# A change to a kernel

A Trainium2 kernel in raw Bass. Each change is traced through the code before it is run; then its result is given, and at the end why.

## The inputs

From the reference program:

~~~python
D_MODEL = 1024
BATCH = 1
SEQ = 256
DEPTH = 2
ATTN_HEADS = 8
ATTN_HEAD_DIM = 64
ATTN_WIDTH = ATTN_HEADS * ATTN_HEAD_DIM
IDX_HEADS = 4
IDX_HEAD_DIM = 64
MAX_TOPK = 256
Q_BLOCK = 128
HGRN_HEADS = 4
HGRN_KEY_DIM = 128
HGRN_VAL_DIM = 128
HGRN_F_WIDTH = HGRN_HEADS * HGRN_KEY_DIM
HGRN_WIDTH = HGRN_HEADS * HGRN_VAL_DIM
HGRN_CHUNK = 64
D_FF = -(-8 * D_MODEL // (3 * 256)) * 256
ROPE_THETA = 10000.0
EPS = 1e-6
IN_WIDTHS = (ATTN_WIDTH, ATTN_WIDTH, ATTN_WIDTH,
             IDX_HEADS * IDX_HEAD_DIM, IDX_HEAD_DIM, IDX_HEADS,
             HGRN_F_WIDTH, HGRN_F_WIDTH, HGRN_WIDTH, HGRN_WIDTH,
             D_MODEL, D_MODEL)
D_IN = sum(IN_WIDTHS)
DEPTH_2 = 1
D_MIX = D_MODEL
ATTN_WIDTH_2 = D_MIX // 2
HEAD_DIM = 64
N_HEADS = ATTN_WIDTH_2 // HEAD_DIM
CONV_WIDTH = D_MIX - ATTN_WIDTH_2
CONV_GROUPS = CONV_WIDTH // HEAD_DIM
CONV_K = 31
D_IN_2 = 3 * ATTN_WIDTH_2 + N_HEADS + 2 * CONV_WIDTH
D_FF_2 = int(math.ceil((8 * D_MODEL / 3) / 256) * 256)
def setup_inputs(seed=0):
    out = dict(first_inputs(seed))
    for name, value in second_inputs(seed + 1).items():
        if name != "x":
            out[name + "_2"] = value
    return out
def setup_inputs(seed=0):
    import zlib
    import numpy as np
    out = dict(_drawn_inputs(seed))
    spreads = {}
    factors = {'norm_mix': 4.07,
     'norm_ffn': 4.4,
     'q_norm': 8.0,
     'k_norm': 8.0,
     'hgrn_norm': 8.0,
     'hgrn_lower_bound': 6.234,
     'conv_b_2': 64.0,
     'conv_ln_g_2': 37.312,
     'conv_ln_b_2': 200.0,
     'mix_pre_g_2': 13.019,
     'mix_post_g_2': 34.224,
     'ffn_pre_g_2': 27.312,
     'ffn_post_g_2': 36.6,
     'ada_b_2': 4.0}
    for name, (base, spread) in spreads.items():
        noise = np.random.default_rng([zlib.crc32(name.encode()), seed]).standard_normal(out[name].shape)
        drawn = base * np.exp(spread * noise) if base else spread * noise
        out[name] = __import__('jax').numpy.asarray(drawn.astype(out[name].dtype))
    for name, factor in factors.items():
        out[name] = (out[name] * factor).astype(out[name].dtype)
    return out
~~~

## The kernel

This version passes the check below. Parts that the changes do not touch are left out, as marked.

~~~python
import math
from contextlib import ExitStack
import numpy as np
import concourse.bass as bass
from concourse import mybir
F32 = mybir.dt.float32
F32R = mybir.dt.float32r
I32 = mybir.dt.int32
U8 = mybir.dt.uint8
ALU = mybir.AluOpType
ACT = mybir.ActivationFunctionType
AX = mybir.AxisListType.X
P = 128
D = 1024
T = 256
NT = T // P
KC = D // P
DH = 64
H = 8
IH = 4
TOPK = 64
RH = 4
# ... lines 23 to 25 left out
CONV_K = 31
SCALE = DH ** -0.5
# ... lines 28 to 34 left out
UC = 256
# ... lines 36 to 77 left out
UNITS = plan_units()
U0 = {b: min(n for n, u in enumerate(UNITS) if u[1] == b) for b in range(3)}
UOUT = {b: min(n for n, u in enumerate(UNITS) if u[0] in ("out", "tout") and u[1] == b) for b in range(3)}
# ... lines 81 to 96 left out
NTH_NORM = {1: 0, 3: 1, 4: 2, 5: 3}
# ... lines 98 to 109 left out
    count, bank, last, out, free_at = {"act": 0, "dve": 0, "gu": 0}, 0, {}, [], []
# ... lines 111 to 134 left out
BANKS, MOD_FREE = plan_banks()
def build(nc, a, out):
    base = (nc.sbuf_base + 31) // 32 * 32
    def at(name, shape, dt, off_kb):
        return nc.alloc_sbuf_tensor_at(name, shape, dt, offset=base + int(off_kb * 1024))[:]
# ... lines 140 to 142 left out
    xT = at("xT", [P, KC, T], F32, 96)
    hh = at("h_hi", [P, KC, T], F32R, 104)
    hl = at("h_lo", [P, KC, T], F32R, 112)
    hn = at("h_norm", [P, KC, T], F32, 120)
    rel = at("rel", [P, IH, T], F32, 120)
    ytm = at("y_tm", [P, NT, 512], F32, 120)
    scr = at("scratch", [P, RH, T], F32, 124)
# ... lines 150 to 183 left out
    prT = at("probsT", [P, H, NT, P], F32, 167)
# ... lines 185 to 187 left out
    ya_h = at("ya_hi", [P, 4, T], F32R, 175)
    ya_l = at("ya_lo", [P, 4, T], F32R, 179)
# ... lines 190 to 208 left out
    cv = at("conv_acc", [P, 4, T], F32, 188)
    diag = [at(f"conv_diagonal{j}", [P, P], F32, (194, 155, 148, 124)[j // 8] + 0.5 * (j % 8)) for j in range(CONV_K)]
    yc_h = at("conv_out_hi", [P, 4, T], F32R, 148)
    yc_l = at("conv_out_lo", [P, 4, T], F32R, 155)
    sgate = at("conv_gate", [P, 2, T], F32, 192)
    lfa = at("f_abs", [8, T], F32, 152)
# ... lines 215 to 221 stand in the diff
    gain_diag = at("gain_diagonal", [P, KC, P], F32, 160)
    top = [base + 199 * 1024]
    def small(name, shape, dt=F32):
        t = nc.alloc_sbuf_tensor_at(name, shape, dt, offset=top[0])[:]
# ... lines 226 to 231 left out
    ones = small("ones", [P, P])
# ... lines 233 to 243 left out
    den = small("row_sum", [P, NT, H])
    cact = small("c_act", [P, KC])
    mod = small("mod", [P, 6, KC])
    gain = small("gain2", [P, 4, KC])
# ... lines 248 to 252 left out
    ident = con[:, 0:P]
# ... lines 254 to 260 left out
    A = [nc.alloc_psum_tensor(f"steps{i}", [P, 512], F32)[:] for i in range(4)]
    sem = nc.alloc_semaphore
    class Event:
        def __init__(self, name, n=1):
            self.sem, self.n, self.seen = sem(name), n, 0
        def at(self, b, i=0):
            return self.sem, b * self.n + i + 1
        def upto(self, b):
            return self.sem, (b + 1) * self.n
# ... lines 270 to 272 left out
        def step(self):
            self.count += 1
            self.last = (self.sem, self.count)
            return self.sem, 1
        def mark(self, event):
            event.seen += 1
            self.last = (event.sem, event.seen)
            return event.sem, 1
# ... lines 281 to 286 left out
    evac = {"act": sem("evac_by_act"), "dve": sem("evac_by_dve")}
# ... lines 288 to 291 left out
    n_sq, n_ms, n_rs, n_hn, n_hi, n_lo = (Event(n, k) for n, k in (
# ... lines 293 to 301 left out
    x_turned, x_set, o_sq2, o_rs2 = Event("x_turned", 4), Event("x_tm_set", 4), Event("out_squares", 4), Event("out_rstd", 2)
# ... lines 303 to 306 left out
    evac["mod"] = ada_read.sem
# ... lines 308 to 314 left out
    a_lg, a_mx, a_ex, a_pt, a_pte, a_pv, a_y, a_yt, a_hi, a_lo = (Event(n, k) for n, k in (
        ("logits", 8), ("row_max_set", 2), ("probs_set", 2), ("probs_transposed", 6), ("probsT_set", 6),
        ("attended", 2), ("y_scaled", 2), ("y_transposed", 2), ("ya_hi_set", 2), ("ya_lo_set", 2)))
    r_k, r_m, r_lv, r_o, r_sq, r_var, r_rs, r_y, r_hi, r_lo, r_free, r_copy = (
        Event(n, k) for n, k in (
# ... lines 320 to 322 left out
    k_long, k_pack = Event("keys_decayed", 6), Event("keys_packed", 7)
    flip_set = Event("reversed_ident_set")
    r_back, r_back_set = Event("values_turned_back"), Event("values_reversed")
    r_diag, m_half = Event("diagonals_taken", 2), Event("merge_half", 2)
# ... lines 327 to 339 stand in the diff
        return UNITS[m][2]
    def unit(b, name):
        return next(m for m, u in enumerate(UNITS) if u[1] == b and u[2] == name and u[0] in ("tm", "tw", "fm"))
    def ncols(m):
# ... lines 344 to 346 left out
    def bank(m, i=0):
        return S[BANKS[m][0][i]]
    def evacuated(m):
        return evac[evac_engine(UNITS[m])], BANKS[m][2]
# ... lines 351 to 356 stand in the diff
        c = (h // 2) % 2
        return B[h % 2 + 2 * (h // 4)][:, T * c:T * c + T]
    def level_bank(i):
        return A[LEVEL_BANK[i]].rearrange("p (c q) -> p c q", c=RH)
# ... lines 361 to 367 left out
    def load_ada(sp, i):
        b, j = i // ADA_LAYER, i % ADA_LAYER
        if j == 0:
            sp.wait_ge(unit_done, UOUT[b])
# ... lines 372 to 376 left out
    def load(sp, m):
# ... lines 378 to 381 left out
        if kind == "merge":
            half = slot.rearrange("p (k n) -> p k n", n=UC)
            sp.dma_start(half[:, 0:4, :], block_cols(a["w_proj_attn"], b, c, w)).then_inc(done, 16)
            sp.dma_start(half[:, 4:8, :], block_cols(a["w_proj_hgrn"], b, c, w)).then_inc(done, 16)
# ... lines 386 to 419 left out
    def _(pe):
# ... lines 421 to 455 left out
        def stream(count, before=None, between=None):
            for _ in range(count):
# ... lines 458 to 467 left out
                for e, c in BANKS[m][1]:
                    pe.wait_ge(evac[e], c)
# ... lines 470 to 488 left out
                elif kind == "tw":
                    k0 = 0 if first_half(UNITS[m]) else 4
                    for t, k in in_order(NT, 4):
# ... lines 492 to 495 left out
                        pe.matmul(dst, h_l[:, k0 + k, ts], hi[:, k, :], start=False, stop=False)
                        mm = pe.matmul(dst, h_h[:, k0 + k, ts], lo[:, k, :], start=False, stop=k0 + k == KC - 1)
                elif kind == "merge":
                    for half in range(2):
                        mm = merge_half(m, half)
                elif kind == "down" and b == 2:
                    pe.wait_ge(*f_lo.at(b, name))
# ... lines 503 to 509 stand in the diff
                    g_h, g_l = gu_h[name % 2], gu_l[name % 2]
                    pe.wait_ge(*f_lo.at(b, name))
                    for n in range(KC):
                        for k in range(2):
                            ws = (slice(None), k, slice(P * n, P * n + P))
                            mm = three(A[n // 2][:, T * (n % 2):T * (n % 2) + T], hi[ws], lo[ws], g_h[:, k, :],
# ... lines 516 to 531 left out
        def half_unit(n):
            m = cur[0]
            if n == 0:
                pe.wait_ge(*lo_at(m))
                for e, c in BANKS[m][1]:
                    pe.wait_ge(evac[e], c)
# ... lines 538 to 545 left out
        def modulation(b, g):
            if g == 0:
                pe.wait_ge(*ones_rounded.at(b))
                pe.wait_ge(evac[MOD_FREE[b][0]], MOD_FREE[b][1])
# ... lines 550 to 567 left out
        def normed(ni, pairs=range(4)):
            return {2 * j: [n_lo.at(NTH_NORM[ni], j)] for j in pairs}
# ... lines 570 to 578 left out
        def attend(b, qt, free):
            n_s = P * (qt + 1)
            qs = slice(P * qt, P * qt + P)
            B = A
            for x in free:
                pe.wait_ge(*x)
            for n, h in enumerate(HEAD_ORDER):
                if (b, qt, n) == (2, 1, 4):
                    yield
                    pe.wait_ge(*a_lo.at(2, 0))
# ... lines 589 to 596 left out
            yield
            pe.wait_ge(*a_ex.at(b, qt))
            n_t = 0
            for h in range(H):
                for s in range(qt + 1):
                    mm = pe.transpose(B[n_t // 4][:, P * (n_t % 4):P * (n_t % 4) + P], pr[:, h, P * s:P * s + P], ident)
                    n_t += 1
# ... lines 604 to 609 stand in the diff
                    pe.wait_ge(*a_pte.at(b, (0, 2)[qt] + h // (4 // (qt + 1))))
                for s in range(qt + 1):
                    mm = pe.matmul(pv[:, DH * h:DH * h + DH], prT[:, h, s, :], v[:, s, DH * h:DH * h + DH],
                                   start=s == 0, stop=s == qt)
            mm.then_inc(a_pv.sem, 1)
            yield
# ... lines 616 to 621 left out
        def last_chunk():
            for e, c in BANKS[UOUT[2] + 3][1]:
                pe.wait_ge(evac[e], c)
# ... lines 625 to 632 left out
            yield
        def gain_rows(i):
            pe.wait_ge(*g_diag.at(i))
            if i == 0:
                pe.wait_ge(*x_set.at(0, 2))
            for c in range(KC):
                mm = pe.matmul(row_bank[i][c // 4][:, P * (c % 4):P * (c % 4) + P], ones, gain_diag[:, c, :], start=True, stop=True)
# ... lines 640 to 652 stand in the diff
            pe.wait_ge(*x_norm.at(0, half))
            pe.wait_ge(*x_scaled.at(0, half))
            for k in range(4 * half, 4 * half + 4):
                for t in range(NT):
                    mm = pe.transpose(A[k // 2][:, T * (k % 2) + P * t:T * (k % 2) + P * t + P],
                                      xn[:, 2 * t + half, P * (k % 4):P * (k % 4) + P], ident)
                if k % 2:
                    mm.then_inc(h_turned.sem, 1)
        def high_parts_first():
# ... lines 662 to 664 left out
            for e, c in BANKS[m][1]:
                pe.wait_ge(evac[e], c)
            hi = wh[m % SPL].rearrange("p (k n) -> p k n", k=KC)
            lo = wl[m % SPL].rearrange("p (k n) -> p k n", k=KC)
            for j in range(4):
                pairs = [(n, k) for n in range(2) for k in (2 * j, 2 * j + 1)]
                pe.wait_ge(*n_hi.at(NTH_NORM[5], j))
# ... lines 672 to 675 left out
                pe.wait_ge(*n_lo.at(NTH_NORM[5], j))
# ... lines 677 to 680 left out
        def feed_forward(b):
            if b == 2:
# ... lines 683 to 686 left out
                pe.wait_ge(*g_set.upto(1))
# ... lines 688 to 692 left out
            pe.wait_ge(*n_rs.at(2 * b + 1))
# ... lines 694 to 719 left out
        def mixer(b):
# ... lines 721 to 767 left out
            second = attend(b, 1, [a_lo.at(b, 0)])
# ... lines 769 to 778 left out
            pe.wait_ge(*a_lo.at(b, 1))
# ... lines 780 to 783 left out
            for i in range(8):
# ... lines 785 to 788 left out
                if i == 2 or i == 6:
                    pe.wait_ge(*(r_diag.upto(b) if i == 2 else r_free.at(b, 2)))
# ... lines 791 to 803 left out
                if i == 1:
                    pe.wait_ge(*r_diag.upto(b))
                    pe.wait_ge(*evacuated(unit(b, "hi1")))
                    pe.wait_ge(*flip_set.at(b))
                    pe.matmul(A[0][:, :], flip, v[:, 1, :], start=True, stop=True).then_inc(r_back.sem, 1)
            stream(1)
            pe.wait_ge(*r_free.upto(b))
            pe.wait_ge(*r_copy.upto(b))
# ... lines 812 to 825 left out
            stream(1, {2 * j: [g_lo.at(b, j)] for j in range(4)})
            stream(3)
            feed_forward(b)
        pe.wait_ge(*ones_set.at(0))
        mixer(0)
        mixer(1)
        pe.wait_ge(*sh_lo.at(0))
# ... lines 833 to 840 stand in the diff
        next(first)
        stream(1)
        next(first)
        stream(1)
        next(second)
        pe.wait_ge(*evacuated(unit(2, "v1")))
        next(first)
        next(taps)
        next(first)
        next(taps)
        next(second)
# ... lines 852 to 869 stand in the diff
        gain_rows(0)
        stream(2)
        gain_rows(1)
        feed_forward(2)
    @block.scalar
    def _(act):
        lane = Lane("act_lane")
# ... lines 877 to 881 left out
        def f(out_, in_, func, **kw):
            return act.activation(out_, in_, func, **kw)
        def split(m):
# ... lines 885 to 890 left out
            f(wh[m % SPL][:, 0:n], raw[m % RAW][:, 0:n], ACT.Copy).then_inc(split_hi, 1)
        def step():
            cur[0] += 1
        def split_ahead():
            split(cur[0] - 1 + SPL)
# ... lines 896 to 908 left out
        def rstd(dst, src, n, ev_in, ev_out, load=True):
# ... lines 910 to 912 left out
            f(dst, src, ACT.Ln, scale=1.0 / n, bias=eps[0:dst.shape[0], :]).then_inc(*lane.step())
            act.wait_ge(*lane.last)
            f(dst, dst, ACT.Exp, scale=-0.5).then_inc(*lane.mark(ev_out))
        def shift_hi(i):
            f(xs_h[:, :, T:T + 2], mod[:, 3 * i, :].unsqueeze(2).broadcast_to([P, KC, 2]), ACT.Copy).then_inc(*lane.mark(sh_hi))
# ... lines 918 to 927 left out
        def square(ni, j):
            f(hn[:, 2 * j:2 * j + 2, :], xT[:, 2 * j:2 * j + 2, :], ACT.Square).then_inc(*lane.mark(n_sq))
        def normed_hi(ni):
            for j in range(4):
                act.wait_ge(*n_hn.at(NTH_NORM[ni], j))
                if ni < 4:
                    f(hh[:, 2 * j:2 * j + 2, :], hn[:, 2 * j:2 * j + 2, :], ACT.Copy).then_inc(*lane.mark(n_hi))
                else:
                    for k in (2 * j, 2 * j + 1):
                        ins = f(hh[:, k, :], hn[:, k, :], ACT.Identity, bias=mod[:, 3 * (ni - 4), k:k + 1])
                        ins.then_inc(*(lane.mark(n_hi) if k % 2 else lane.step()))
        def diagonal_gains(i):
            for c in range(KC):
                ins = f(gain_diag[:, c, :], ident, ACT.Copy, scale=gain[:, 2 + i, c:c + 1])
                ins.then_inc(*(lane.mark(g_diag) if c == KC - 1 else lane.step()))
        def rows_in(i):
            for n in range(2):
                act.wait_ge(*g_row.at(i, n))
# ... lines 946 to 952 stand in the diff
            act.wait_ge(*lane.last)
            f(dst[:, t:t + 1], sums[:, 2 * t + 1:2 * t + 2], ACT.Ln, scale=1.0 / D, bias=rest[:, t:t + 1]).then_inc(*lane.step())
            act.wait_ge(*lane.last)
# ... lines 956 to 968 stand in the diff
            out_squares(1, p_part.at(0, 1))
            out_factor(0)
            out_squares(2, p_part.at(0, 2))
            x_squares(0)
            out_squares(3, (unit_done, UOUT[2] + 4))
# ... lines 974 to 977 left out
            f(rs_x, rest_x, ACT.Ln, scale=1.0 / D, bias=eps).then_inc(*lane.step())
            act.wait_ge(*lane.last)
            f(rs_x, rs_x, ACT.Exp, scale=-0.5).then_inc(*lane.mark(x_rs))
            act.wait_ge(*lane.last)
            for j in (2, 3):
                f(xn[:, j, :], x_tm[:, j, :], ACT.Copy, scale=rs_x[:, 1:2]).then_inc(*lane.mark(x_scaled))
            for j in range(4):
# ... lines 985 to 996 stand in the diff
            for j in range(4):
                out_squares(j, d_part.at(2, j) if j < 3 else (unit_done, len(UNITS)))
                if j % 2:
                    out_factor(j // 2)
        def attend(b, qt):
            n_s = P * (qt + 1)
            B = A
            act.wait_ge(*a_mx.at(b, qt))
            for h in range(H):
                scale = qsc[:, H * qt + h:H * qt + h + 1] if b < 2 else SCALE
                ins = f(pr[:, h, 0:n_s], pr[:, h, 0:n_s], ACT.Exp, scale=scale, bias=mx[:, qt, h:h + 1],
                        accum_out=den[:, qt, h:h + 1])
# ... lines 1009 to 1012 left out
            yield
            n_b = 2 * (qt + 1)
            for i in range(n_b):
                act.wait_ge(*a_pt.at(b, (0, 2)[qt] + i))
                if qt == 0:
                    dst = prT[:, 4 * i:4 * i + 4, 0, :]
                else:
# ... lines 1020 to 1025 stand in the diff
            yield
        def feed_forward(b):
            if b < 2:
                f(ones_r, ones, ACT.Copy).then_inc(*lane.mark(ones_rounded))
            for i in range(FS):
# ... lines 1031 to 1047 left out
                f(gu_h[i % 2].rearrange("p c t -> p (c t)"), gu, ACT.Copy).then_inc(f_hi.sem, 1)
                lane.last = f_hi.at(b, i)
                if b < 2 and i - 1 in ADA_STEPS:
                    for j in ADA_GROUPS[ADA_STEPS.index(i - 1)]:
# ... lines 1052 to 1055 left out
                        f(ada_h[:, j % 4, :], ada_sum[:, j % 4, :], ACT.Copy).then_inc(ada_hi, 1)
# ... lines 1057 to 1064 left out
        def mixer(b, x_ready):
# ... lines 1066 to 1115 left out
            for qt in range(NT):
# ... lines 1117 to 1120 left out
                for i in range(2):
                    src = (A[2 + i] if qt == 0 else A[i]).rearrange("p (c t) -> p c t", c=2)
                    ins = f(rel.rearrange("p (c i) t -> p i c t", i=2)[:, i, :, 0:n_s], src[:, :, 0:n_s], ACT.Relu,
                            scale=DH ** -0.5)
# ... lines 1125 to 1149 left out
            first, second = attend(b, 0), attend(b, 1)
# ... lines 1151 to 1192 left out
            for i in range(8):
# ... lines 1194 to 1217 left out
                else:
                    f(AT[:, :, 2, :], level_bank(i), ACT.Copy).then_inc(*lane.mark(r_copy))
# ... lines 1220 to 1222 left out
            for i in range(2):
                act.wait_ge(*r_o.at(b, i))
                f(scr[:, 2 * i:2 * i + 2, :].rearrange("p c t -> p (c t)"), A[2 + i], ACT.Square).then_inc(*lane.mark(r_sq))
            act.preload_act_table_set("natural_log_exp_and_others")
            halves = [rso[:, 2 * i:2 * i + 2, :].rearrange("p c t -> p (c t)") for i in range(2)]
            for i in range(2):
                act.wait_ge(*r_var.at(b, i))
                f(halves[i], A[i], ACT.Ln, scale=1.0 / P, bias=eps).then_inc(*lane.step())
            act.wait_ge(*lane.last)
            for i in range(2):
                f(halves[i], halves[i], ACT.Exp, scale=-0.5).then_inc(*lane.mark(r_rs))
            tick()
            unit_in()
            f(gb[:, 6:8, :], b2(here()), ACT.Copy).then_inc(*emptied())
            act.wait_ge(*r_y.at(b))
            f(yh_h, scr, ACT.Copy).then_inc(*lane.mark(r_hi))
# ... lines 1239 to 1241 left out
            for j in range(4):
                tick()
                act.wait_ge(*g_mix.at(b, j))
                f(hh[:, 2 * j:2 * j + 2, :].rearrange("p c t -> p (c t)"), mixa[j % 2], ACT.Copy).then_inc(*lane.mark(g_hi))
            for j in range(4):
                step()
                act.wait_ge(*evacuated(UOUT[b] + j))
# ... lines 1249 to 1267 left out
        rstd(rs, A[0][:, 0:T], D, n_ms.at(4), n_rs)
        def diagonals(n):
            for j in range(8 * n, min(8 * n + 8, CONV_K)):
                o = COLS["conv_w"][0] + CONV_K * 3 + j
                ins = f(diag[j], ident, ACT.Copy, scale=par[:, o:o + 1])
                ins.then_inc(*(lane.mark(c_diag) if j in (7, 15, 23, CONV_K - 1) else lane.step()))
        tick()
# ... lines 1275 to 1280 stand in the diff
        bf = pc("b_f")[0:8, :]
        f(lfa, z, ACT.Abs, bias=bf).then_inc(*lane.step())
        act.wait_ge(*lane.last)
        f(lfa, lfa, ACT.Exp, scale=-1.0).then_inc(*lane.step())
        act.wait_ge(*lane.last)
        f(lfa, lfa, ACT.Ln, bias=1.0).then_inc(*lane.mark(c_f))
# ... lines 1287 to 1292 left out
        f(qa[DH:DH + H], ident[DH:DH + H, DH:DH + H].unsqueeze(2).broadcast_to([H, H, T]), ACT.Copy).then_inc(*lane.step())
        act.wait_ge(*c_cum.at(0))
        f(ka[DH:DH + H], lfa.unsqueeze(1).broadcast_to([H, H, T]), ACT.Copy, scale=-1.0 / SCALE).then_inc(*lane.mark(c_rows))
        act.wait_ge(*n_lo.upto(NTH_NORM[4]))
        for i, dst in enumerate((qa, ka)):
            for j in range(2):
                step()
                unit_in()
                for n in range(2):
                    ins = f(dst[0:DH, 4 * j + n:4 * j + 4:2, :], b2(here())[DH * n:DH * n + DH], ACT.Copy)
                    ins.then_inc(*(emptied() if n else lane.step()))
# ... lines 1304 to 1309 stand in the diff
            step()
            unit_in()
            f(v[:, :, UC * j:UC * j + UC], b2(here()), ACT.Copy).then_inc(*emptied())
            if j == 0:
                next(first)
                diagonals(3)
            split_ahead()
        next(first)
        next(second)
# ... lines 1319 to 1334 stand in the diff
            act.wait_ge(*lane.last)
            f(yc_h[:, c, :], cv[:, c, :], ACT.Copy).then_inc(*lane.mark(c_hi))
        diagonal_gains(0)
        tick()
# ... lines 1339 to 1348 left out
    def _(dve):
        lane = Lane("dve_lane")
        cur = [0]
        tt, ts_, stt = dve.tensor_tensor, dve.tensor_scalar, dve.scalar_tensor_tensor
# ... lines 1353 to 1362 left out
        def step():
            cur[0] += 1
        def split_ahead(behind=(0,)):
            for n in behind:
                split(cur[0] - 1 + SPL - n)
# ... lines 1368 to 1378 left out
        def fold(j, squares, done):
            dve.wait_ge(*squares)
            tt(hn[:, 2 * j, :], hn[:, 2 * j, :], hn[:, 2 * j + 1, :], ALU.add).then_inc(*lane.mark(done))
        def shift_lo(i):
            dve.wait_ge(*sh_hi.at(i))
            tt(xs_l[:, :, T:T + 2], mod[:, 3 * i, :].unsqueeze(2).broadcast_to([P, KC, 2]),
               xs_h[:, :, T:T + 2].bitcast(F32), ALU.subtract).then_inc(*lane.mark(sh_lo))
# ... lines 1386 to 1462 left out
        def qk(b, i, x):
# ... lines 1464 to 1469 left out
            tt(x, x, rot, ALU.add).then_inc(*lane.step())
            dve.wait_ge(*qk_rs.at(b, 0))
            ts_(qsc, qsc, SCALE, None, ALU.mult).then_inc(*lane.step())
# ... lines 1473 to 1475 left out
            tt(x3, x3, qss[:, i, :].unsqueeze(2).broadcast_to([P, NT * H, DH]), ALU.mult).then_inc(*lane.mark(qk_rot))
        def select(b, qt):
# ... lines 1478 to 1481 left out
            for h in range(IH):
                w = iwh[:, qt, h:h + 1]
                if h == 0:
                    ts_(sc, rel[:, h, 0:n_s], w, None, ALU.mult).then_inc(*lane.step())
# ... lines 1486 to 1490 left out
            stt(sc, seen, -NEG, sc, ALU.add, ALU.add).then_inc(*lane.step())
# ... lines 1492 to 1501 left out
            ts_(sel[:, qt, 0:n_s], sc, TAKEN, None, ALU.is_equal).then_inc(*lane.step())
            dve.wait_ge(*lane.last)
            stt(sel[:, qt, 0:n_s], sel[:, qt, 0:n_s], -NEG, seen, ALU.mult, ALU.add).then_inc(*lane.mark(s_sel))
            yield
        def attend(b, qt, bias):
            n_s = P * (qt + 1)
            B = A
            if qt:
                dve.wait_ge(*a_pt.at(b, 1))
            for n, h in enumerate(HEAD_ORDER):
# ... lines 1512 to 1515 left out
                dve.tensor_tensor_reduce(pr[:, h, 0:n_s], logit_bank(B, h)[:, 0:n_s], bias,
                                            1.0, TAKEN, ALU.add, ALU.max, mx[:, qt, h:h + 1]).then_inc(*lane.step())
# ... lines 1518 to 1520 left out
            else:
                ts_(mx[:, qt, :], mx[:, qt, :], -SCALE, None, ALU.mult).then_inc(*lane.mark(a_mx))
            yield
# ... lines 1524 to 1530 stand in the diff
            yield
            dve.wait_ge(*a_hi.at(b, qt))
            src = (B[3] if qt == 0 else B[1]).rearrange("p (c q) -> p c q", c=4)
            qs = slice(P * qt, P * qt + P)
            tt(ya_l[:, :, qs], src, ya_h[:, :, qs].bitcast(F32), ALU.subtract).then_inc(*lane.mark(a_lo))
            yield
# ... lines 1537 to 1539 left out
        def longer_blocks(i):
            first, second = halves(blk[i], 1)
            tt(blk[i + 1].unsqueeze(3), first, second, ALU.mult).then_inc(*lane.step())
        def longer_decay(b, i):
# ... lines 1544 to 1551 left out
            tt(k1, k1, ahead.unsqueeze(3).broadcast_to([P, RH, n, h]), ALU.mult).then_inc(*lane.step())
            if i < 6:
                tt(k2, k2, behind.unsqueeze(3).broadcast_to([P, RH, n, h]), ALU.mult).then_inc(*lane.mark(k_long))
            dve.wait_ge(*r_lv.at(b, 2 + i))
            tt(q2, q2, first.broadcast_to([P, RH, T // (2 * h), h]), ALU.mult).then_inc(*lane.mark(r_m))
        def take(b, i):
            h = 2 ** i
            dve.wait_ge(*(r_free.at(b, i - 1) if i else r_diag.upto(b)))
# ... lines 1560 to 1563 left out
        def sum_ada(i):
# ... lines 1565 to 1567 left out
            ts_(acc, w[:, 0, :], cact[:, 0:1], None, ALU.mult).then_inc(*lane.step())
# ... lines 1569 to 1572 left out
        def feed_forward(b):
            if b < 2:
                dve.wait_ge(*cact_set.at(0))
            for i in range(FS):
# ... lines 1577 to 1579 left out
                if late:
                    if i == 0:
                        dve.wait_ge(*n_rs.at(2 * b + 1))
# ... lines 1583 to 1615 left out
        def mixer(b):
# ... lines 1617 to 1658 left out
            first, second = attend(b, 0, sel[:, 0, 0:P]), attend(b, 1, sel[:, 1, :])
# ... lines 1660 to 1786 left out
        def setup_lb():
# ... lines 1788 to 1806 left out
            ts_(oml, lbs, -1.0, 1.0, ALU.mult, ALU.add).then_inc(*lane.mark(lb_set))
        def setup_rope():
# ... lines 1809 to 1819 left out
            for t in range(NT):
                ts_(ang[:, t, :], inv, posf[:, t:t + 1], None, ALU.mult).then_inc(*lane.step())
            for i, (dst, turn, add) in enumerate(((sinT[:, :, 32:64], 0.0, 0.0), (cosT[:, :, 0:32], 0.25, math.pi / 2))):
                k, r = rope_w[:, 1 + 2 * i], rope_w[:, 2 + 2 * i]
                dve.wait_ge(*lane.last)
                ts_(k, ang, 1 / two_pi, turn, ALU.mult, ALU.add).then_inc(*lane.step())
                dve.wait_ge(*lane.last)
                ts_(k, k, magic, magic, ALU.add, ALU.subtract).then_inc(*lane.step())
                src = ang
                for p_ in parts:
                    dve.wait_ge(*lane.last)
                    stt(r, k, -p_, src, ALU.mult, ALU.add).then_inc(*lane.step())
                    src = r
                dve.wait_ge(*lane.last)
                ts_(r, r, add, math.pi * (1 - 1e-7), ALU.add, ALU.min).then_inc(*lane.step())
# ... lines 1835 to 1837 left out
        def setup_tables():
            dve.wait_ge(*rope_trig.at(0))
            dve.tensor_copy(cosT[:, :, 32:64], cosT[:, :, 0:32]).then_inc(*lane.step())
            ts_(sinT[:, :, 0:32], sinT[:, :, 32:64], -1.0, None, ALU.mult).then_inc(*lane.step())
            dve.wait_ge(*lane.last)
        dve.memset(ones, 1.0).then_inc(*lane.mark(ones_set))
# ... lines 1844 to 1848 left out
        dve.wait_ge(*n_rs.at(4))
# ... lines 1850 to 1852 left out
        dve.memset(upad[:, :, 0:CONV_K - 1], 0.0).then_inc(*lane.step())
        ts_(vis, vis, -NEG, None, ALU.add).then_inc(*lane.step())
        def conv(taps, chunks):
            for j in taps:
                for c in chunks:
                    o = COLS["conv_w"][0] + CONV_K * c + j
                    w, src = par[:, o:o + 1], upad[:, c, j:j + T]
                    if j == 0:
                        ts_(cv[:, c, :], src, w, pc("conv_b", c), ALU.mult, ALU.add).then_inc(*lane.step())
# ... lines 1862 to 1868 stand in the diff
        dve.wait_ge(*v_sig.at(0))
        for c in range(2):
            ins = stt(upad[:, c, CONV_K - 1:PADW], cv[:, 2 + c, :], sbias[:, 1, c:c + 1], sgate[:, c, :], ALU.add, ALU.mult)
            ins.then_inc(*(lane.mark(v_set) if c else lane.step()))
        dve.wait_ge(*lane.last)
        conv(range(0, 1), (0, 1))
        split_ahead()
# ... lines 1876 to 1879 left out
        dve.wait_ge(*c_f.at(0))
        ts_(lfm, bank(m)[0:8, 0:T], pc("b_f")[0:8, :], 0.0, ALU.add, ALU.min).then_inc(*emptied())
        dve.wait_ge(*lane.last)
        tt(lfm, lfm, lfa, ALU.subtract).then_inc(*lane.step())
        dve.wait_ge(*lane.last)
        for t in range(NT):
            s = slice(P * t, P * t + P)
            dve.tensor_tensor_scan(lfa[:, s], ones[0:8, :], lfm[:, s], lfa[:, P * t - 1:P * t] if t else 0.0,
                                      ALU.mult, ALU.add).then_inc(*(lane.mark(c_cum) if t else lane.step()))
# ... lines 1889 to 1903 left out
        first, second = (attend(2, qt, vis[:, T - P * (qt + 1):T]) for qt in range(NT))
# ... lines 1905 to 1907 left out
        next(second)
        next(first)
        conv(range(18, 22), (2,))
        next(first)
        conv(range(22, 26), (2,))
        next(second)
# ... lines 1914 to 1928 stand in the diff
        for c in range(4):
            dve.wait_ge(*c_hi.at(0, c))
            tt(yc_l[:, c, :], cv[:, c, :], yc_h[:, c, :].bitcast(F32), ALU.subtract).then_inc(*lane.mark(c_lo))
        def gained_out(i, j):
            dve.wait_ge(*g_set.at(i, j % 2))
            dve.wait_ge(*o_sq2.at(i, j))
            tt(yg[:, j, :], A[j], gain_row[i][:, j % 2, :], ALU.mult).then_inc(*lane.step())
# ... lines 1936 to 1943 left out
        dve.wait_ge(*x_set.upto(0))
# ... lines 1945 to 1951 left out
        tt(rest_x, sum_x[:, 0:4:2], sum_x[:, 1:4:2], ALU.add).then_inc(*lane.mark(x_ms2))
        dve.wait_ge(*x_rs.at(0))
        for j in range(2):
            ts_(xn[:, j, :], x_tm[:, j, :], rs_x[:, 0:1], None, ALU.mult).then_inc(*lane.mark(x_norm))
# ... lines 1956 to 1967 stand in the diff
        low(0)
        low(1)
        affine(3)
        low(2)
        low(3)
        split_ahead()
# ... lines 1974 to 2030 left out
~~~

## The check

Each version is built for the chip and then run in the instruction-level simulator with its race detector on. The run must end, and the outputs must be finite and agree with the reference within bounds. A version can fail by a data race, a semaphore race, a deadlock, NaN or inf, wrong values, a read of memory that it has not written, or a refusal by the build. The simulator fills memory that was never written with NaN and refuses most reads of bytes that still belong to an earlier tile.

## Change 1, to the kernel above

~~~diff
--- before.py
+++ after.py
@@ -215,7 +215,8 @@
     lfm = at("f_min", [8, T], F32, 153)
     y2 = at("y2", [P, KC, T], F32, 128)
     ytmp = at("y2_term", [P, 2, T], F32, 136)
-    x_tm = at("x_tm", [P, 4, 512], F32, 128)
+    x_tm = hn.rearrange("p (j c) t -> p j (c t)", j=4)
+    hn2 = at("h_norm_third", [P, KC, T], F32, 128)
     yg = at("y_gained", [P, 4, 512], F32, 136)
     gain_row = [at("mixer_gain_row", [P, 2, 512], F32, 144), at("ffn_gain_row", [P, 2, 512], F32, 152)]
     xn = at("x_tm_normed", [P, 4, 512], F32, 167)
@@ -327,13 +328,15 @@
     g_sig, g_scaled = Event("gates_set", 2), Event("gates_scaled", 3)
     f_act, q_act, hg_act = Event("forget_set", 2), Event("hgrn_q_set", 2), Event("hgrn_gate_set", 2)
     g_mix, g_hi, g_lo = Event("mixed", 4), Event("mixed_hi", 4), Event("mixed_lo", 4)
+    y_pv, y_y, y_yt, y_hi, y_lo = (Event("second_" + n, 2) for n in ("attended", "y_scaled", "y_transposed", "ya_hi_set", "ya_lo_set"))
     f_gu, f_hi, f_lo = Event("gu_set", FS), Event("gu_hi_set", FS), Event("gu_lo_set", FS)
     evac["gu"] = f_gu.sem
     c_diag, c_tap, c_pe = Event("diagonals_set", 4), Event("last_chunk_summed"), Event("last_chunk_set")
+    c_fold2 = Event("conv_squares_folded")
     c_rows, v_set = Event("cum_rows_set"), Event("values_set")
-    c_f, c_cum, c_conv, c_ms, c_mu, c_cen, c_sq, c_var, c_rs, c_aff, c_act, c_hi, c_lo = (
+    c_f, c_cum, c_fold, c_ms, c_mu, c_cen, c_sq, c_var, c_rs, c_aff, c_act, c_hi, c_lo = (
         Event(n, k) for n, k in (
-            ("f_parts", 1), ("cum_set", 1), ("conv_set", 1), ("conv_sum", 1), ("conv_mean", 1),
+            ("f_parts", 1), ("cum_set", 1), ("conv_folded", 1), ("conv_sum", 1), ("conv_mean", 1),
             ("conv_centred", 1), ("conv_squares", 1), ("conv_var", 1), ("conv_rstd", 1), ("conv_affine", 4),
             ("conv_silu", 4), ("conv_hi_set", 4), ("conv_lo_set", 4)))
     def name_of(m):
@@ -351,6 +354,7 @@
     HEAD_ORDER = (0, 2, 1, 3, 4, 6, 5, 7)
     conv_bank = bank(UOUT[2] + 3)
     turn_bank = [bank(UOUT[2] + j) for j in range(3)]
+    y_bank = [A[1], turn_bank[0]]
     row_bank = [turn_bank[1:3], [turn_bank[2], conv_bank]]
     sum_x, rest_x, rs_x = den[:, 0, 4:8], den[:, 1, 2:4], mx[:, 0, 0:2]
     def logit_bank(B, h):
@@ -503,7 +507,9 @@
                     mm = turned(hi, lo, gu_h[name % 2], gu_l[name % 2], 0, name == 0, d_part if name == FS - 1 else None)
                 elif kind == "tout":
                     y_h, y_l, k0 = (ya_h, ya_l, 2 * name) if name < 2 else (yc_h, yc_l, 2 * name - 4)
-                    pe.wait_ge(*(a_lo.upto(2) if name < 2 else c_lo.at(0, k0 + 1)))
+                    if name == 0:
+                        pe.wait_ge(*a_lo.at(2, 0))
+                    pe.wait_ge(*(y_lo.at(0, name) if name < 2 else c_lo.at(0, k0 + 1)))
                     mm = turned(hi, lo, y_h, y_l, k0, name == 0, p_part if name == 3 else None)
                 elif kind == "down":
                     ready(0)
@@ -604,6 +610,27 @@
                     if n_t % 4 == 0:
                         mm.then_inc(a_pt.sem, 1)
             yield
+            if (b, qt) == (2, 1):
+                for half in range(2):
+                    for h in range(4 * half, 4 * half + 4):
+                        if h % 2 == 0:
+                            pe.wait_ge(*a_pte.at(b, 2 + h // 2))
+                        for s in range(2):
+                            mm = pe.matmul(B[2 * half][:, DH * (h - 4 * half):DH * (h - 4 * half) + DH], prT[:, h, s, :],
+                                           v[:, s, DH * h:DH * h + DH], start=s == 0, stop=s == 1)
+                    mm.then_inc(y_pv.sem, 1)
+                for half in range(2):
+                    yield
+                    if half:
+                        for e, n in BANKS[UOUT[2]][1]:
+                            pe.wait_ge(evac[e], n)
+                    pe.wait_ge(*y_y.at(0, half))
+                    for c in range(2):
+                        mm = pe.transpose(y_bank[half][:, P * c:P * c + P],
+                                          ytm[:, 1, 256 * half + P * c:256 * half + P * c + P], ident)
+                    mm.then_inc(y_yt.sem, 1)
+                yield
+                return
             pv = B[2] if qt == 0 else B[0]
             for h in range(H):
                 if h % (4 // (qt + 1)) == 0:
@@ -640,13 +667,8 @@
                 if c % 4 == 3:
                     mm.then_inc(g_row.sem, 1)
         def turn_x(j):
-            if j < 3:
-                for e, c in BANKS[UOUT[2] + j][1]:
-                    pe.wait_ge(evac[e], c)
-            else:
-                pe.wait_ge(*x_set.at(0, 0))
             for c in range(4):
-                mm = pe.transpose(turn_bank[j % 3][:, P * c:P * c + P], xT[:, 4 * (j % 2) + c, P * (j // 2):P * (j // 2) + P],
+                mm = pe.transpose(A[(j + 1) % 4][:, P * c:P * c + P], xT[:, 4 * (j % 2) + c, P * (j // 2):P * (j // 2) + P],
                                   ident)
             mm.then_inc(x_turned.sem, 1)
         def turn_h(half):
@@ -833,8 +855,16 @@
         stream(1, gained(4))
         norm_sum(4)
         stream(1)
-        stream(7, normed(4))
+        pe.wait_ge(*n_rs.at(4))
+        turn_x(0)
+        turn_x(1)
+        stream(4, normed(4))
+        turn_x(2)
+        stream(1)
+        turn_x(3)
+        stream(2)
         pe.wait_ge(*c_rows.at(0))
+        pe.wait_ge(*x_set.upto(0))
         first = attend(2, 0, [evacuated(unit(2, "k1"))])
         second = attend(2, 1, [a_pte.at(2, 1)])
         taps = last_chunk()
@@ -852,18 +882,13 @@
         next(taps)
         next(taps)
         next(second)
-        for j in range(3):
-            turn_x(j)
-        pe.wait_ge(*c_pe.at(0))
-        pe.wait_ge(*c_conv.at(0))
-        for k in range(4):
-            mm = pe.matmul(conv_bank[:, T:2 * T], ones, cv[:, k, :], start=k == 0, stop=k == 3)
+        pe.wait_ge(*c_fold.at(0))
+        mm = pe.matmul(conv_bank[:, T:2 * T], ones, hn2[:, 0, :], start=True, stop=True)
         mm.then_inc(c_ms.sem, 1)
         next(second)
-        turn_x(3)
-        pe.wait_ge(*c_sq.at(0))
-        for k in range(4):
-            mm = pe.matmul(conv_bank[:, 0:T], ones, scr[:, k, :], start=k == 0, stop=k == 3)
+        next(second)
+        pe.wait_ge(*c_fold2.at(0))
+        mm = pe.matmul(conv_bank[:, 0:T], ones, scr[:, 0, :], start=True, stop=True)
         mm.then_inc(c_var.sem, 1)
         next(second)
         stream(2)
@@ -946,7 +971,7 @@
                 f(gain_row[i][:, n, :], row_bank[i][n], ACT.Copy).then_inc(*lane.mark(g_set))
         def x_turned_in(j):
             act.wait_ge(*x_turned.at(0, j))
-            f(x_tm[:, j, :], turn_bank[j % 3], ACT.Copy).then_inc(*lane.mark(x_set))
+            f(x_tm[:, j, :], A[(j + 1) % 4], ACT.Copy).then_inc(*lane.mark(x_set))
         def row_factor(dst, sums, rest, t, event):
             act.wait_ge(*lane.last)
             f(rest[:, t:t + 1], sums[:, 2 * t:2 * t + 1], ACT.Identity, scale=1.0 / D, bias=eps).then_inc(*lane.step())
@@ -956,13 +981,13 @@
             f(dst[:, t:t + 1], dst[:, t:t + 1], ACT.Exp, scale=-0.5).then_inc(*lane.mark(event))
         def out_squares(j, ready):
             act.wait_ge(*ready)
-            f(hn[:, 2 * j:2 * j + 2, :].rearrange("p c t -> p (c t)"), A[j], ACT.Square, accum_out=den[:, 0, j:j + 1])\
+            f(hn2[:, 2 * j:2 * j + 2, :].rearrange("p c t -> p (c t)"), A[j], ACT.Square, accum_out=den[:, 0, j:j + 1])\
                 .then_inc(*lane.mark(o_sq2))
         def out_factor(t):
             row_factor(rs_t, den[:, 0, 0:4], den[:, 1, 0:2], t, o_rs2)
         def x_squares(j):
             act.wait_ge(*x2_new.at(0, j))
-            f(hn[:, 2 * j:2 * j + 2, :].rearrange("p c t -> p (c t)"), x_tm[:, j, :], ACT.Square, accum_out=sum_x[:, j:j + 1])\
+            f(hn2[:, 2 * j:2 * j + 2, :].rearrange("p c t -> p (c t)"), x_tm[:, j, :], ACT.Square, accum_out=sum_x[:, j:j + 1])\
                 .then_inc(*(lane.mark(x_sq2) if j == 3 else lane.step()))
         def mixer_out():
             out_squares(0, p_part.at(0, 0))
@@ -985,12 +1010,12 @@
                 if j == 2:
                     act.wait_ge(*h_turned.at(0, 2))
                     for k in (4, 5):
-                        f(hn[:, k, :], A[2][:, T * (k % 2):T * (k % 2) + T], ACT.Identity, scale=gain[:, 1, k:k + 1],
+                        f(hn2[:, k, :], A[2][:, T * (k % 2):T * (k % 2) + T], ACT.Identity, scale=gain[:, 1, k:k + 1],
                           bias=mod[:, 3, k:k + 1]).then_inc(*lane.step())
                     act.wait_ge(*lane.last)
                 else:
                     act.wait_ge(*n_hn.at(NTH_NORM[5], j if j < 2 else 2))
-                f(hh[:, 2 * j:2 * j + 2, :], hn[:, 2 * j:2 * j + 2, :], ACT.Copy).then_inc(*lane.mark(n_hi))
+                f(hh[:, 2 * j:2 * j + 2, :], hn2[:, 2 * j:2 * j + 2, :], ACT.Copy).then_inc(*lane.mark(n_hi))
             rows_in(1)
         def final_out():
             act.preload_act_table_set("natural_log_exp_and_others")
@@ -1020,6 +1045,13 @@
                     dst = prT[:, 2 * i:2 * i + 2, :, :].rearrange("p h s q -> p (h s) q")
                 f(dst, B[i].rearrange("p (n q) -> p n q", n=4), ACT.Copy).then_inc(*lane.mark(a_pte))
             yield
+            if (b, qt) == (2, 1):
+                for half in range(2):
+                    act.wait_ge(*y_yt.at(0, half))
+                    f(ya_h[:, 2 * half:2 * half + 2, P:2 * P], y_bank[half][:, 0:256].rearrange("p (c q) -> p c q", c=2), ACT.Copy)\
+                        .then_inc(*lane.mark(y_hi))
+                yield
+                return
             act.wait_ge(*a_yt.at(b, qt))
             src = (B[3] if qt == 0 else B[1]).rearrange("p (c q) -> p c q", c=4)
             f(ya_h[:, :, P * qt:P * qt + P], src, ACT.Copy).then_inc(*lane.mark(a_hi))
@@ -1275,6 +1307,9 @@
         normed_hi(4)
         shifted_in(sgate, here(), ACT.Sigmoid, v_sig)
         tick(2)
+        act.wait_ge(*n_lo.upto(NTH_NORM[4]))
+        x_turned_in(0)
+        x_turned_in(1)
         act.preload_act_table_set("natural_log_exp_and_others")
         unit_in()
         z = bank(here())[0:8, 0:T]
@@ -1304,6 +1339,8 @@
                 split_ahead()
                 if not (i and j):
                     diagonals(2 * i + j)
+                if i != j:
+                    x_turned_in(2 + i)
         first, second = attend(2, 0), attend(2, 1)
         next(first)
         for j in range(2):
@@ -1319,16 +1356,13 @@
         act.wait_ge(*c_tap.at(0))
         f(cv[:, 3, :], conv_bank[:, 0:T], ACT.Identity, bias=pc("conv_b", 3)).then_inc(*lane.mark(c_pe))
         next(second)
-        for j in range(3):
-            x_turned_in(j)
         act.wait_ge(*gains_set.at(1))
         act.wait_ge(*c_ms.at(0))
         f(rs, conv_bank[:, T:2 * T], ACT.Copy, scale=1.0 / 512).then_inc(*lane.mark(c_mu))
         act.wait_ge(*c_cen.at(0))
         f(scr, cv, ACT.Square).then_inc(*lane.mark(c_sq))
-        x_turned_in(3)
+        next(second)
         rstd(rs, conv_bank[:, 0:T], 512, c_var.at(0), c_rs)
-        next(second)
         for c in range(4):
             act.wait_ge(*c_aff.at(0, c))
             f(cv[:, c, :], cv[:, c, :], ACT.Silu, bias=pc("ln_b", c)).then_inc(*lane.mark(c_act))
@@ -1524,7 +1558,22 @@
             dve.wait_ge(*a_ex.at(b, qt))
             dve.reciprocal(den[:, qt, :], den[:, qt, :]).then_inc(*lane.step())
             dve.wait_ge(*lane.last)
-            dve.wait_ge(*a_pv.at(b, qt))
+            if (b, qt) != (2, 1):
+                dve.wait_ge(*a_pv.at(b, qt))
+            if (b, qt) == (2, 1):
+                for half in range(2):
+                    dve.wait_ge(*y_pv.at(0, half))
+                    hs = slice(4 * half, 4 * half + 4)
+                    tt(ytm[:, 1, 256 * half:256 * half + 256].rearrange("p (h d) -> p h d", h=4),
+                       B[2 * half][:, 0:256].rearrange("p (h d) -> p h d", h=4),
+                       den[:, 1, hs].unsqueeze(2).broadcast_to([P, 4, DH]), ALU.mult).then_inc(*lane.mark(y_y))
+                    yield
+                for half in range(2):
+                    dve.wait_ge(*y_hi.at(0, half))
+                    tt(ya_l[:, 2 * half:2 * half + 2, P:2 * P], y_bank[half][:, 0:256].rearrange("p (c q) -> p c q", c=2),
+                       ya_h[:, 2 * half:2 * half + 2, P:2 * P].bitcast(F32), ALU.subtract).then_inc(*lane.mark(y_lo))
+                yield
+                return
             pv = B[2] if qt == 0 else B[0]
             tt(ytm[:, qt, :].rearrange("p (h d) -> p h d", h=H), pv.rearrange("p (h d) -> p h d", h=H),
                       den[:, qt, :].unsqueeze(2).broadcast_to([P, H, DH]), ALU.mult).then_inc(*lane.mark(a_y))
@@ -1862,7 +1911,7 @@
                     else:
                         dve.wait_ge(lane.sem, lane.count + 1 - len(chunks))
                         ins = stt(cv[:, c, :], src, w, cv[:, c, :], ALU.mult, ALU.add)
-                        ins.then_inc(*(lane.mark(c_conv) if j == CONV_K - 1 and c == 2 else lane.step()))
+                        ins.then_inc(*lane.step())
         step()
         shifted_evac(cv[:, 2:4, :], 1, True)
         dve.wait_ge(*lane.last)
@@ -1914,15 +1963,26 @@
         conv(range(26, CONV_K), (2,))
         step()
         split_ahead()
+        dve.wait_ge(*lane.last)
+        tt(hn2[:, 0, :], cv[:, 0, :], cv[:, 1, :], ALU.add).then_inc(*lane.step())
+        dve.wait_ge(*lane.last)
+        tt(hn2[:, 0, :], hn2[:, 0, :], cv[:, 2, :], ALU.add).then_inc(*lane.step())
+        dve.wait_ge(*lane.last)
+        dve.wait_ge(*c_pe.at(0))
+        tt(hn2[:, 0, :], hn2[:, 0, :], cv[:, 3, :], ALU.add).then_inc(*lane.mark(c_fold))
         step()
         split_ahead()
         step()
         dve.wait_ge(*c_mu.at(0))
-        dve.wait_ge(*c_pe.at(0))
         tt(cv, cv, rs.unsqueeze(1).broadcast_to([P, 4, T]), ALU.subtract).then_inc(*lane.mark(c_cen))
-        split_ahead()
+        next(second)
+        dve.wait_ge(*c_sq.at(0))
+        tt(scr[:, 0:2, :], scr[:, 0:2, :], scr[:, 2:4, :], ALU.add).then_inc(*lane.step())
+        dve.wait_ge(*lane.last)
+        tt(scr[:, 0, :], scr[:, 0, :], scr[:, 1, :], ALU.add).then_inc(*lane.mark(c_fold2))
         next(second)
         next(second)
+        split_ahead()
         dve.wait_ge(*c_rs.at(0))
         for c in range(4):
             stt(cv[:, c, :], cv[:, c, :], pc("ln_g", c), rs, ALU.mult, ALU.mult).then_inc(*lane.mark(c_aff))
@@ -1956,12 +2016,12 @@
         def affine(j):
             dve.wait_ge(*h_turned.at(0, j))
             for k in (2 * j, 2 * j + 1):
-                ins = ts_(hn[:, k, :], A[j][:, T * (k % 2):T * (k % 2) + T], gain[:, 1, k:k + 1], mod[:, 3, k:k + 1],
+                ins = ts_(hn2[:, k, :], A[j][:, T * (k % 2):T * (k % 2) + T], gain[:, 1, k:k + 1], mod[:, 3, k:k + 1],
                           ALU.mult, ALU.add)
                 ins.then_inc(*(lane.mark(n_hn) if k % 2 else lane.step()))
         def low(j):
             dve.wait_ge(*n_hi.at(NTH_NORM[5], j))
-            tt(hl[:, 2 * j:2 * j + 2, :], hn[:, 2 * j:2 * j + 2, :], hh[:, 2 * j:2 * j + 2, :].bitcast(F32), ALU.subtract)\
+            tt(hl[:, 2 * j:2 * j + 2, :], hn2[:, 2 * j:2 * j + 2, :], hh[:, 2 * j:2 * j + 2, :].bitcast(F32), ALU.subtract)\
                 .then_inc(*lane.mark(n_lo))
         affine(0)
         affine(1)
~~~

### Trace

1. Hunks in order.
- `x_tm` becomes a view of `hn`; `hn2` takes 128 KB.
- New events `y_pv, y_y, y_yt, y_hi, y_lo` (2 each), `c_fold`, `c_fold2`; `c_conv` goes.
- `y_bank = [A[1], turn_bank[0]]`.
- `tout` waits on `a_lo.at(2, 0)` and `y_lo`.
- PE `attend(2, 1)` works by halves, in `B[0]`, `B[2]`, then `y_bank`.
- `turn_x` loses its waits and writes `A[(j + 1) % 4]`; it is issued inside the projections.
- The conv sums become one matmul each, on `hn2[:, 0, :]` and `scr[:, 0, :]`.
- ACT: `x_turned_in` moves earlier; squares, affine and `n_hi` use `hn2`; `attend(2, 1)` copies by halves.
- DVE: halves of `ytm`, two folds, `affine` and `low` on `hn2`.

2. PSUM for the early turns. j = 0, 1, 2, 3 gives A[1], A[2], A[3], A[0]. PE first does `pe.wait_ge(*n_rs.at(4))`. That event comes from `rstd(rs, A[0][:, 0:T], ...)`, so A[0] has been read. The norm is over the finished xT, so A banks feeding that xT have been consumed. Before logits, PE waits `x_set.upto(0)`, value 4, so ACT has read all four turned banks. This closes.

3. Can the early turns deadlock? PE runs `stream(4)`, `turn_x(2)`, `stream(1)`, `turn_x(3)`, `stream(2)`. The seven units are f, gate, value, then q twice and k twice. ACT reads the second q unit (i=0, j=1), the fifth, then `x_turned_in(2)`; PE has issued turn 2 before that unit. At (1, 0), the sixth unit, it takes turn 3, issued before the sixth. Turns 0 and 1 wait on `n_lo`, which DVE makes without them. No cycle.

4. Is hn free when `x_turned_in(0)` writes it? ACT does `act.wait_ge(*n_lo.upto(NTH_NORM[4]))`. The last readers of normalised hn are the `n_hi` copies on ACT and the subtraction that marks `n_lo`. Closed.

5. PE generator for (2, 1). The calls are: #1 four logits, #2 the rest, #3 transposes of `pr`, #4 both products, #5 transposes of half 0, #6 of half 1. Bank checks: half 0 in B[0] starts after `a_pte.at(2, 2)`; half 1 in B[2] starts after index 4, ACT's copy of bank 2. At h=6 index 5 is reached, the last of 6. `y_bank[0]` = A[1] was copied at index 3, before half 0 ends. Closed.

6. Cross-engine order there. DVE: `c_fold`, wait `c_mu`, `c_cen`, then `y_y` half 0, wait `c_sq`, `c_fold2`, `y_y` half 1, both `y_lo`. ACT: `c_mu`, wait `c_cen`, `c_sq`, both `y_hi`, then wait `c_var`. PE: `c_ms`, products, half 0, wait `c_fold2`, `c_var`, half 1. PE needs `c_fold2`, which needs `c_sq` and `y_pv` half 0; both products are issued before that wait. ACT's second `y_hi` needs half 1, issued after `c_var` without any ACT event later than `c_sq`. No deadlock. Semaphore counts: `y_*` get 2 marks each and are waited at 1 and 2.

7. Removed waits of `turn_x` on `BANKS[UOUT[2] + j][1]`. Bank 0 gets its wait back before half 1. `turn_bank[1]` and `[2]` are next used by `gain_rows`, after the attention whose products need the v units evacuated, and after `y_lo`. The earlier evacuations stand before those in the engines' queues. No fault shown.

8. hn2 at 128 to 136 KB. First write is `tt(hn2[:, 0, :], cv[:, 0, :], cv[:, 1, :], ALU.add)` on DVE. The names in that range on lines 150 to 208 are left out, so what was last there cannot be checked; only the third add waits `c_pe`. Later, `out_squares(0)` overwrites `hn2[:, 0:2]` after `c_mu`, which followed PE's read. Operands are fp32 in SBUF, legal for DVE and PE.

9. Now the life of `x_tm` at its new place. `hn` is `at("h_norm", [P, KC, T], F32, 120)`: 8 × 256 × 4 = 8192 bytes, 120 to 128 KB. Rows j = 0..3 of x_tm are 2 KB each: 120, 122, 124, 126 KB. Does anything else write these between `x_turned_in` and the last read? `ytm = at("y_tm", [P, NT, 512], F32, 120)` covers 120 to 124. `scr = at("scratch", [P, RH, T], F32, 124)` covers 124 to 128. `diag[24..30]` use offset 124 + 0.5·(j % 8), up to 127.5 KB.

10. Who writes them in layer 2 after the turn? PE waits `x_set.upto(0)` before `attend(2, ...)`, so all four rows are in place first. Then:
- DVE `tt(ytm[:, qt, :]...)` for (2, 0) writes 120 to 122, all of `x_tm[:, 0, :]`.
- The new `tt(ytm[:, 1, 256 * half:...])` writes 122 to 124, all of `x_tm[:, 1, :]`.
- ACT `diagonals(3)`, in the v loop, writes diag 24 to 30 over 124 to 127.5.
- ACT `f(scr, cv, ACT.Square)` writes 124 to 128, rows 2 and 3.
So all four rows are lost.

11. Is x_tm read afterwards? `x_squares` reads `x_tm[:, j, :]` after `x2_new`, and `xn` is `x_tm` times `rs_x`. DVE reaches `dve.wait_ge(*x_set.upto(0))` in the output section. The in-between lines 1945 to 1951 are left out, but x2 needs the mixer output, which needs the attention, so the residual add must come after these writes. No second turn restores x: `turn_x` is called once per j. The residual used is attention output for columns of token block 0 and 1, and conv squares for the rest.

12. Does a race come first? The x_tm writes precede PE's `x_set` wait; DVE's ytm write waits `a_pv`, and diag and scr follow `a_mx` or `c_cen`. The ytm bytes are read by PE transposes before `y_yt`, and the final adds follow `p_part`. scr is read by PE before `c_var`, and DVE later waits `c_rs`. All shown pairs are ordered, so the overwrite is silent. The bytes are written and finite, so no NaN, and these are fixed-address overlays already aliased in the passing code (rel, ytm, hn), so no refusal by the build follows.

13. Ranking. The loss of all of x_tm is certain on every schedule; the residual and its norm sums come from other data, and the output differs everywhere. A race in the unseen part of 128 to 136 KB is only possible. The forecast is that the run ends with finite but wrong output.

Verdict before the run: it gives wrong values (chance of passing: 4 in 100).

### Result

The version read memory that it had not written, or went out of bounds.

~~~text
RuntimeError: Attempt to read data for sbuf tensor h_norm_64 (id: 21) accessed memory that's potentially conflicting with
  - y_tm_66 (line 139, 
~~~

## Trying a fix

Steps 9 to 11 found it: the read of `h_norm_64` conflicting with `y_tm_66` is likely `x_tm` being read after `ytm` took its bytes; the message is cut after `(line 139,`, so the reader is unseen. The repair needs 8 KB untouched by attention and convolution: the turned `xT`.

~~~diff
--- before.py
+++ after.py
@@ -216,5 +216,5 @@
     y2 = at("y2", [P, KC, T], F32, 128)
     ytmp = at("y2_term", [P, 2, T], F32, 136)
-    x_tm = hn.rearrange("p (j c) t -> p j (c t)", j=4)
+    x_tm = xT.rearrange("p (j c) t -> p j (c t)", j=4)
     hn2 = at("h_norm_third", [P, KC, T], F32, 128)
     yg = at("y_gained", [P, 4, 512], F32, 136)
@@ -1308,7 +1308,4 @@
         shifted_in(sgate, here(), ACT.Sigmoid, v_sig)
         tick(2)
-        act.wait_ge(*n_lo.upto(NTH_NORM[4]))
-        x_turned_in(0)
-        x_turned_in(1)
         act.preload_act_table_set("natural_log_exp_and_others")
         unit_in()
@@ -1341,5 +1338,7 @@
                     diagonals(2 * i + j)
                 if i != j:
-                    x_turned_in(2 + i)
+                    act.wait_ge(*x_turned.at(0, 2 + i))
+                    x_turned_in(2 * i)
+                    x_turned_in(2 * i + 1)
         first, second = attend(2, 0), attend(2, 1)
         next(first)
~~~

Rows 0 and 1 cover chunks 0 to 3 of `xT`, read by turns 0 and 2; rows 2 and 3 cover chunks read by turns 1 and 3. Waits for counts 3 and 4 therefore precede each overwrite, and neither adds a new dependency. `n_lo` is awaited before the loop. `x_set` still reaches 4 in order. The risks are an unseen later reader of `xT` and a fault around `hn2` at 128 KB; a pass is likelier. Chance of passing: 77 in 100.

The patched version passed the check.

The pass, in the simulator and not on a chip, confirms that `xT` can hold the turned rows and that `hn2` may stay at 128 KB. That no unseen line reads `xT` later was a guess which the run bears out. The patch cures the fault and keeps the change's PE order. It gives up the early copies of turns 0 and 1, whose banks stay full until the projection loop; moving those copies was not tested alone.

## Why change 1 failed

The deciding rule is printed with the check: the simulator refuses most reads of bytes that still belong to an earlier tile. Here the message names `h_norm`, of which `x_tm` was a view, as the tensor read and `y_tm` as the one in conflict. Before the change `x_tm` lay at 128 KB, clear of `ytm`, `scr` and `diag[24]` to `diag[30]`, so nothing printed came between its writes and its reads. By the code's addresses and order, a chip would lose the residual too.

The trace in hindsight. Steps 9 to 11 reached the real overlap; step 12 failed on its kind: "so the overwrite is silent" is false. It weighed NaN and a refusal by the build but never tested the printed rule on reads, which stops the run before any output is compared, so step 13's forecast that the run ends with finite but wrong output is false too. Step 12's "DVE's ytm write waits `a_pv`" also holds for (2, 0) only: the new halves of (2, 1) skip that wait and take `y_pv`, so their order still stands.

Step 11 is also wrong on detail. `turn_x` uses `P * (j // 2)` for tokens, so rows 0 and 1 are both token block 0, and rows 2 and 3 block 1. Row 2 holds sums after the DVE fold into `scr[:, 0:2, :]`, not plain squares.

The possible race at 128 to 136 KB in steps 8 and 13 is not borne out: the patched version keeps `hn2` there and passes.

To carry over. When a change moves a long-lived buffer onto a fixed-address overlay, list every name through which those bytes are written between its write and its last read. Most reads after a write through another tensor over those bytes are refused by this checker before wrong values can show.
